# A change to a kernel

A Trainium2 kernel in raw Bass. Each change is traced through the code before it is run; then its result is given, and at the end why.

## The inputs

From the reference program:

~~~python
D_MODEL = 1024
BATCH = 1
SEQ = 1024
DEPTH = 2
DEC_BATCH = 8
DEC_SEQ = 4
PAST_LEN = 512
PAGE_SIZE = 128
N_EVEN = (DEPTH + 1) // 2
N_ODD = DEPTH // 2
RET_H = 4
RET_DK = 128
RET_DV = 128
RET_CHUNK = 128
ROPE_BASE = 10000.0
ATT_H = 4
ATT_DH = 128
ATT_BLOCK = 128
IDX_H = 8
IDX_DIM = 64
TOPK_MAX = 256
REL_BUCKETS = 32
REL_MAX_DIST = 128
POOL_WINDOWS = (2, 4, 8, 16)
POOL_GROUPS = 4
POOL_DIM = D_MODEL // 2
POOL_GC = POOL_DIM // POOL_GROUPS
POOL_PAST = 15
D_INNER = D_MODEL // 2
SSM_P = 64
SSM_H = D_INNER // SSM_P
SSM_G = 2
SSM_N = 128
CONV_W = 4
CONV_DIM = D_INNER + 2 * SSM_G * SSM_N
SSD_CHUNK = 128
FF_DIM = -(-8 * D_MODEL // (3 * 256)) * 256
EPS = 1e-6
EVEN_SPLITS = (RET_H * RET_DK, RET_H * RET_DK, RET_H * RET_DV, RET_H * RET_DV,
               ATT_H * ATT_DH, ATT_H * ATT_DH, ATT_H * ATT_DH, IDX_H * IDX_DIM, IDX_DIM, IDX_H)
EVEN_PROJ = sum(EVEN_SPLITS)
ODD_SPLITS = (POOL_DIM, D_INNER, CONV_DIM, SSM_H)
ODD_PROJ = sum(ODD_SPLITS)
~~~

The reference program's inputs, by name, type and shape:

~~~text
x_prompt: float32 [1, 1024, 1024]
x_sample: float32 [8, 4, 1024]
cache_k: float32 [1, 40, 128, 4, 128]
cache_v: float32 [1, 40, 128, 4, 128]
cache_kidx: float32 [1, 40, 128, 64]
state_ret: float32 [1, 8, 4, 128, 128]
state_pool: float32 [1, 8, 15, 512]
state_conv: float32 [1, 8, 3, 1024]
state_ssm: float32 [1, 8, 8, 64, 128]
page_table: int32 [8, 4]
norm_mix: float32 [2, 1024]
norm_ffn: float32 [2, 1024]
w_in_even: float32 [1, 1024, 4168]
w_out_even: float32 [1, 1024, 1024]
q_norm: float32 [1, 128]
k_norm: float32 [1, 128]
rel_bias: float32 [32, 4]
w_in_odd: float32 [1, 1024, 2056]
w_out_odd: float32 [1, 1024, 1024]
pool_w: float32 [1, 4, 128, 128]
pool_scale: float32 [1, 512]
conv_w: float32 [1, 4, 1024]
conv_b: float32 [1, 1024]
dt_bias: float32 [1, 8]
a_log: float32 [1, 8]
d_skip: float32 [1, 8]
ssm_norm: float32 [1, 512]
w_gate: float32 [2, 1024, 2816]
w_up: float32 [2, 1024, 2816]
w_down: float32 [2, 2816, 1024]
~~~

## The kernel

This version passes the check below. Parts that the changes do not touch are left out, as marked.

~~~python
import math
from contextlib import ExitStack
import numpy as np
import concourse.bass as bass
from concourse import mybir
F32 = mybir.dt.float32
F32R = mybir.dt.float32r
I32 = mybir.dt.int32
U32 = mybir.dt.uint32
ALU = mybir.AluOpType
ACT = mybir.ActivationFunctionType
AX = mybir.AxisListType
P = 128
D = 1024
KD = D // P
SEQ = 1024
NB, NT = 8, 4
NS = NB * NT
T = SEQ + NS
TILES = SEQ // P + 1
SMP = TILES - 1
THIRD = T // 3
H = 4
# ... lines 24 to 41 left out
EVEN_TM = 7
# ... lines 43 to 48 left out
def host_constants():
# ... lines 50 to 81 left out
    for tt in range(NT):
        new = tt - (np.arange(NS) % NT)
# ... lines 84 to 115 left out
def spread(ap, at, n):
    dims = list(ap.ap)
    dims.insert(1 + at, [0, n])
    return bass.AP(ap.tensor, ap.offset, dims)
# ... lines 120 to 123 left out
def build_program(nc, ins, outs, const_dram, place, kept):
    with ExitStack() as whole:
        g = Room()
        g.nc = nc
        g.ins, g.outs = ins, outs
        g.sems = []
        def new_semaphore(name):
            g.sems.append(nc.alloc_semaphore(name))
            return g.sems[-1]
        g.sem = new_semaphore
        g.slot_sems = lambda name, n: [new_semaphore(f"{name}{i}") for i in range(n)]
# ... lines 135 to 139 left out
        def scratch(name, shape):
            return nc.dram_tensor(name, shape, F32).ap()
        g.proj = scratch("proj", [EVEN_TM, T, 512])
        g.proj_t = scratch("proj_t", [3, P, H, T])
        g.xt_spill = scratch("xt_spill", [P, KD, T])
        g.bias_row = scratch("bias_row", [H, 384])
        g.gain = whole.enter_context(nc.sbuf_tensor("gain", [P, 4, KD], F32))
        begins = {}
        def room(stack, name, shape, dt=F32, side=None):
            left = -(-nc.sbuf_base // 32) * 32
            tile = stack.enter_context(nc.sbuf_tensor(name, shape, dt, side=side))
            begins[name] = nc.sbuf_top if side == "right" else left
            return tile
        g.room = room
# ... lines 154 to 160 left out
        with ExitStack() as even:
            with ExitStack() as att:
                with ExitStack() as normed:
# ... lines 164 to 166 left out
                    g.qd = room(att, "qd", [P, NB, 2, NT, NT])
                    g.new_keys = room(att, "new_keys", [ID, NS])
                    g.wsum = room(att, "wsum", [P, 2, NS])
                    with ExitStack() as st:
                        g.xt = room(st, "xt0", [P, KD, T])
# ... lines 172 to 174 left out
                        g.xt_spilled, g.ix_w_in = new_semaphore("xt_spilled"), g.slot_sems("ix_weights", 2)
# ... lines 176 to 180 left out
                    g.qt = room(att, "qt", [P, H, T])
                    g.kt = room(att, "kt", [P, H, T])
                    stage_project_even(g)
# ... lines 184 to 193 stand in the diff
            g.xt = room(whole, "xt", [P, KD, T])
            halves(even, "ffn0")
            f = ffn_rooms(g, 0, even)
            f.norm = deferred_norm(g, 2, "n1")
            stage_project_out(g, f, ins["w_out_even"][0], "oe", reload=True)
            f.next = deferred_norm(g, 1, "n2")
            f.next_weight = ins["w_in_odd"][0][:, ODD_XBC:ODD_XBC + P]
            stage_ffn(g, f)
        with ExitStack() as odd:
# ... lines 203 to 207 left out
            stage_project_out(g, f, ins["w_out_odd"][0], "oo", reload=False)
# ... lines 209 to 215 left out
def stage_front(g):
    nc = g.nc
    rows_in, gain_in, ident_in = g.slot_sems("rows_in", 3), g.sem("gain_in"), g.sem("ident_in")
    eps_set, root, inverted, scaled = (g.sem(f"n0_{n}") for n in ("eps", "root", "inverted", "scaled"))
    squared = g.sem("n0_squared")
    raw_turned, left_placed, right_placed = g.sem("raw_turned"), g.sem("raw_left_placed"), g.sem("raw_right_placed")
    turned, rounded, lowered = g.sem("n0_turned"), g.sem("n0_rounded"), g.sem("n0_lowered")
    w_rounded = g.sem("ix_early_rounded")
    with ExitStack() as st:
# ... lines 225 to 231 left out
        block = st.enter_context(nc.Block())
# ... lines 233 to 237 left out
        def _(sp):
            sp.dma_start(g.c("ident"), g.const_dram[:, 0:P]).then_inc(ident_in, 16)
            for t in range(TILES):
                if t >= 3:
                    sp.wait_ge(scaled, t - 2)
                    sp.wait_ge(raw_turned, 2 * (t - 2))
                src = g.ins["x_prompt"][0, t * P:(t + 1) * P, :] if t < SMP else \
                    g.ins["x_sample"].rearrange("b t d -> (b t) d")
                sp.dma_start(ring[0:rows(t), t % 3, :], src).then_inc(rows_in[t % 3], 16)
                if t == 0:
                    sp.dma_start(gain[:, :], g.ins["norm_mix"][0].partition_broadcast(P)).then_inc(gain_in, 16)
# ... lines 249 to 258 stand in the diff
            for p in range(2):
                width = index_width(INDEX_ORDER[p])
                pool.wait_ge(g.ix_w_in[p], 16)
                part = slice(0, KD * width)
                pool.tensor_copy(g.ix_wh[:, p, part], g.ix_w[:, p, part]).then_inc(w_rounded, 1)
                pool.wait_ge(w_rounded, p + 1)
                pool.tensor_tensor(g.ix_wl[:, p, part], g.ix_w[:, p, part], g.ix_wh[:, p, part].bitcast(F32),
                                   ALU.subtract).then_inc(g.ix_w_split, 1)
        @block.tensor
        def _(pe):
            def raw(t):
                pe.wait_ge(rows_in[t % 3], 16 * (t // 3 + 1))
                for half, free in ((0, left_placed), (1, right_placed)):
# ... lines 272 to 278 left out
            def normed(t):
                pe.wait_ge(scaled, t + 1)
                for half in range(2):
# ... lines 282 to 288 left out
                    last.then_inc(turned, 1)
# ... lines 290 to 296 left out
        def _(act):
            def measure(t):
                n = rows(t)
                act.wait_ge(rows_in[t % 3], 16 * (t // 3 + 1))
                act.activation(waste[0:n, :], ring[0:n, t % 3, :], ACT.Square, scale=D ** -0.5,
                               accum_out=mean[0:n, t:t + 1]).then_inc(squared, 1)
                act.wait_ge(squared, t + 1)
                act.activation(inverse[0:n, t:t + 1], mean[0:n, t:t + 1], ACT.Sqrt, bias=eps[0:n, :]
                               ).then_inc(root, 1)
            act.wait_ge(eps_set, 1)
            for t in range(TILES + 1):
                if t < TILES:
                    measure(t)
                if t >= 1:
                    for half in range(2):
                        act.wait_ge(turned, 2 * (t - 1) + half + 1)
                        act.copy(turned_half(g.hh, t - 1, half), bank(4 + (2 * (t - 1) + half) % 4, t - 1)
                                 ).then_inc(rounded, 1)
                if t < TILES:
                    act.wait_ge(raw_turned, 2 * t + 1)
                    act.copy(turned_half(g.xt, t, 0), bank(2 * (t % 2), t)).then_inc(left_placed, 1)
        @block.vector
        def _(dve):
            dve.wait_ge(gain_in, 16)
            for t in range(TILES + 1):
                if t < TILES:
# ... lines 323 to 326 left out
                    if t >= 2:
                        dve.wait_ge(turned, 2 * (t - 1))
# ... lines 329 to 338 left out
                if t < TILES:
                    dve.wait_ge(raw_turned, 2 * t + 2)
                    dve.tensor_copy(turned_half(g.xt, t, 1), bank(2 * (t % 2) + 1, t)).then_inc(right_placed, 1)
# ... lines 342 to 350 left out
def stage_index(g):
# ... lines 352 to 357 left out
    spread_made, spread_read, sample_q, moved = (g.sem(f"ix_s_{n}") for n in ("spread", "read", "q", "moved"))
    chain = g.sem("ix_chain")
    LP = len(INDEX_ORDER)
    with ExitStack() as st:
# ... lines 362 to 366 left out
        freed = g.xt[:, :, :].rearrange("p k n -> p (k n)")
# ... lines 368 to 375 left out
        key_rows = g.ins["cache_kidx"][0].rearrange("n p d -> (n p) d")
        block = st.enter_context(nc.Block())
        units = [(t, h) for t in range(2, SMP) for h in range(IH)]
        def unit_bank(n):
# ... lines 380 to 385 stand in the diff
            sp.wait_ge(high_made, 1)
            sp.dma_start(second, kwt[0:ID, :]).then_inc(second_in, 16)
            sp.wait_ge(kw_copied, 3)
            sp.dma_start(g.outs["kidx_prompt"][0, 0].rearrange("(t p) d -> p t d", p=P), kw[:, 0:SMP, 0:ID]
                         ).then_inc(stored, 16)
            sp.dma_start(g.outs["kidx_sample"][0].rearrange("b t d -> (b t) d"), kw[0:NS, SMP, 0:ID]
                         ).then_inc(stored, 16)
            sp.wait_ge(sample_q, 2)
            with nc.allow_non_contiguous_dma("the samples' queries, to the other half of the partitions"):
                sp.dma_start(g.qd[ID:2 * ID, :, 0, :, :], g.qd[0:ID, :, 0, :, :]).then_inc(moved, 16)
                sp.dma_start(g.qd[0:ID, :, 1, :, :], g.qd[ID:2 * ID, :, 1, :, :]).then_inc(moved, 16)
            sp.wait_ge(moved, 32)
            sp.wait_ge(stored, 32)
        @block.gpsimd
        def _(pool):
            for n, (w, l) in enumerate((("norm_mix", 0), ("norm_mix", 1), ("norm_ffn", 0), ("norm_ffn", 1))):
                with nc.allow_non_contiguous_dma("a vector of 1024 across the partitions"):
                    pool.dma_start(g.gain[:, n, :], g.ins[w][l].rearrange("(k p) -> p k", p=P)).then_inc(gains_in, 16)
            with nc.allow_non_contiguous_dma("a small table"):
                pool.wait_ge(g.xt_spilled, 16 * KD)
                pool.dma_start(table, g.ins["page_table"].rearrange("b n -> (b n)").partition_broadcast(P)
                               ).then_inc(table_in, 16)
            pool.wait_ge(gains_in, 64)
            pool.wait_ge(table_in, 16)
            pool.wait_ge(g.rest_in, 16)
            pool.tensor_scalar(ids, table, float(PAGE), g.c("page_row"), ALU.mult, ALU.add
                               ).then_inc(ids_ready, 1)
            pool.wait_ge(ids_ready, 1)
            for page in range(NB * NPAGE):
                if page % 7 == 0:
                    pool.wait_ge(projected, page // 7 + 1)
                pool.indirect_dma_start(out=g.index_pages[:, page, :], out_offset=None, in_=key_rows,
                                        in_offset=bass.IndirectOffsetOnAxis(ap=ids[:, page:page + 1], axis=0)
                                        ).then_inc(g.pages_in, 16)
# ... lines 420 to 464 left out
        def _(act):
# ... lines 466 to 470 left out
            act.wait_ge(g.xt_spilled, 16 * KD)
# ... lines 472 to 499 left out
        def _(dve):
            done = [0]
            def link(op):
                done[0] += 1
                op.then_inc(chain, 1)
                dve.wait_ge(chain, done[0])
# ... lines 506 to 546 left out
            for par in range(2):
# ... lines 548 to 550 left out
                dve.tensor_tensor(g.qd[half, :, par, :, :], high, low_part, ALU.add).then_inc(sample_q, 1)
# ... lines 552 to 594 left out
def stage_project_even(g):
    nc = g.nc
    N = EVEN_TM * TILES
# ... lines 598 to 601 left out
    NA = 2 * TILES
    raw_in, w_rounded, w_split, first_split = (g.slot_sems("pe_raw_in", RAW), g.sem("pe_rounded"), g.sem("pe_split"),
                                               g.sem("pe_first_split"))
# ... lines 605 to 610 stand in the diff
    q_gain_made, bias_made, bias_read, bias_out = (g.sem(f"pe_{n}") for n in
                                                   ("q_gain", "bias_made", "bias_read", "bias_out"))
    found, replaced = g.sem("pe_found"), g.sem("pe_replaced")
    heads_in, keys_in, gate_in = g.slot_sems("pe_heads_in", 3), g.slot_sems("pe_keys_in", 2), g.slot_sems("pe_gate_in", 2)
# ... lines 615 to 618 left out
    sample_in, s0_in, laid, rs_scored, rs_masked, kb_made, s_kv, s_added, s_decayed = (
        g.sem(f"rt_s_{n}") for n in ("in", "state_in", "laid", "scored", "masked", "made", "kv", "added", "decayed"))
    s_turned, s_placed, s_scored, s_rectified, s_summed, s_read = (
        g.sem(f"pe_s_{n}") for n in ("turned", "placed", "scored", "rectified", "summed", "read"))
    with ExitStack() as st:
# ... lines 624 to 629 stand in the diff
        og = g.room(st, "pe_og", [P, OG, 512])
        r_ms = g.room(st, "pe_r_ms", [P, TILES * H])
        ms = g.room(st, "pe_ms", [P, NA * H])
# ... lines 633 to 635 left out
        rb = g.room(st, "pe_rb", [32, H])
        in_kt, in_qt = (x[:, :, :].rearrange("p h n -> p (h n)") for x in (g.kt, g.qt))
# ... lines 638 to 643 left out
        tables = in_qt[:, 0:g.const_dram.shape[1] - g.kept]
# ... lines 645 to 651 left out
        qz = in_kt[:, 1792:2816].rearrange("p (h b i) -> p h b i", h=H, b=NB)
# ... lines 653 to 655 left out
        block = st.enter_context(nc.Block())
# ... lines 657 to 676 left out
        def wait_split(engine, s):
            if s >= KD:
                engine.wait_ge(w_split, KD // 2 + s - KD + 1)
            else:
                engine.wait_ge((w_split, first_split)[s % 2], s // 2 + 1)
# ... lines 682 to 690 left out
        def _(sp):
# ... lines 692 to 699 left out
            sp.dma_start(tables, g.const_dram[:, g.kept:]).then_inc(tables_in, 16)
            for s in range(RAW, KD):
                load(s)
            with nc.allow_non_contiguous_dma("small tables"):
                sp.dma_start(rb[:, :], g.ins["rel_bias"]).then_inc(small_in, 16)
                sp.dma_start(q_gain[:, :], g.ins["q_norm"][0].rearrange("(p o) -> p o", o=1)).then_inc(small_in, 16)
                sp.dma_start(k_gain[:, :], g.ins["k_norm"][0].partition_broadcast(P)).then_inc(small_in, 16)
# ... lines 707 to 719 left out
            def retention_step(n):
                if n == FIRST_SCORES + 2:
                    sp.wait_ge(bias_out, 16)
# ... lines 723 to 747 left out
                if n == CHUNK + TILES + 1:
# ... lines 749 to 753 left out
                            sp.wait_ge(stored[(b * TILES + SMP) % OUT], stored_by(b * TILES + SMP))
                        sp.dma_start(buf, g.proj[BLOCKS[b], SEQ:T, :]).then_inc(sample_in, 16)
                    sp.wait_ge(r_done, 1)
                    sp.dma_start(g.outs["ret_prompt"][0, 0].rearrange("h d e -> d h e"), by_heads(R[:, SMP % 2, :])
                                 ).then_inc(state_out, 16)
                if n == CHUNK + TILES + 3:
                    sp.wait_ge(gated, SMP)
                    sp.wait_ge(state_out, 16)
                    sp.dma_start(S0.rearrange("p b (h e) -> p b h e", h=H),
                                 g.ins["state_ret"][0].rearrange("b h d e -> d b h e")).then_inc(s0_in, 16)
                if n == S_KV + 3:
# ... lines 765 to 769 left out
            for n in range(N + 3):
                mi, t = at(n)
                if mi + 1 < EVEN_TM:
# ... lines 773 to 788 left out
                if n < N and mi in (RG, RV, AV) and stores(n):
# ... lines 790 to 794 left out
                            g.outs["v_sample"][0].rearrange("b t h d -> (b t) (h d)")
                        sp.dma_start(dst, out[0:rows(t), n % OUT, :]).then_inc(stored[n % OUT], 16)
# ... lines 797 to 806 stand in the diff
        def _(pe):
            def turn(n):
# ... lines 809 to 825 left out
                last.then_inc(turned, 1)
# ... lines 827 to 899 left out
            def turn_out(c):
# ... lines 901 to 907 left out
                last.then_inc(turned, 1)
            def retention_step(n):
# ... lines 910 to 925 left out
                if n == S_OUT:
                    pe.wait_ge(rs_masked, 1)
                    pe.wait_ge(laid, 1)
# ... lines 929 to 970 left out
        def _(act):
            def high(s):
# ... lines 973 to 979 left out
                act.copy(wh[:, s % WS, :], raw[:, s % RAW, :]).then_inc(w_rounded, 1)
            def wait_out(n):
# ... lines 982 to 987 left out
                if mi in (AK, AQ):
                    act.wait_ge(turned, turn_of(p) + 1)
# ... lines 990 to 1013 left out
            def turned_to_ft(i, bank, t):
                act.wait_ge(turned, i + 1)
# ... lines 1016 to 1018 left out
            def turn_copy(n):
# ... lines 1020 to 1023 left out
                act.wait_ge(turned, i + 1)
# ... lines 1025 to 1030 left out
                else:
# ... lines 1032 to 1034 left out
                    act.activation(g.qt[:, :, cols], src, ACT.Copy, scale=q_gain[:, 0:1]).then_inc(t_copied, 1)
# ... lines 1036 to 1058 left out
            def measure_out(c):
                r, part = slice(0, rows(c)), r_ms[0:rows(c), c * H:(c + 1) * H]
                act.wait_ge(made, c + 1)
                if c >= OG:
                    act.wait_ge(turned, 2 * TILES + c - OG + 1)
# ... lines 1064 to 1111 left out
        def _(pool):
            def rotate(n):
# ... lines 1114 to 1116 left out
                if n >= FT:
                    pool.wait_ge(turned, n - FT + 1)
# ... lines 1119 to 1132 left out
            def gain(n):
# ... lines 1134 to 1136 left out
                pool.tensor_tensor(x, x, spread(k_gain[r, :], 0, H), ALU.mult).then_inc(gained, 1)
# ... lines 1138 to 1153 left out
            def retention_step(n):
# ... lines 1155 to 1157 left out
                if n == S_SCORES - 1:
# ... lines 1159 to 1162 left out
                    last.then_inc(laid, 1)
# ... lines 1164 to 1188 left out
        def _(dve):
# ... lines 1190 to 1192 left out
            def link(op):
                done[0] += 1
                op.then_inc(r_chain, 1)
                dve.wait_ge(r_chain, done[0])
# ... lines 1197 to 1210 left out
            def carry(c):
                new, old = R[:, (c + 1) % 2, :], R[:, c % 2, :]
# ... lines 1213 to 1215 left out
                if c == 0:
                    dve.tensor_copy(new, g.ps[:, KV, :]).then_inc(state, 1)
                else:
                    dve.wait_ge(state, c)
                    dve.tensor_tensor(new, g.ps[:, KV, :], old, ALU.add).then_inc(state, 1)
# ... lines 1221 to 1224 left out
            def duties(n):
# ... lines 1226 to 1239 left out
                if n == S_SCORES:
                    dve.wait_ge(rs_scored, 1)
                    dve.tensor_tensor(ss, g.ps[0:NS, SCORE, 0:H * NS].rearrange("p (h i) -> p h i", h=H),
                                      spread(g.c("upper_s")[0:NS, :], 0, H), ALU.mult).then_inc(rs_masked, 1)
# ... lines 1244 to 1265 left out
def gather_pages(g, pool, name, b, arrived):
    slot = page_slot(name, b)
    for p in range(NPAGE):
        n = b * NPAGE + p
        pool.indirect_dma_start(out=g.pages[:, slot, p, :], out_offset=None,
                                in_=g.ins[name][0].rearrange("n p h d -> (n p) (h d)"),
                                in_offset=bass.IndirectOffsetOnAxis(ap=g.ids[:, n:n + 1], axis=0)
                                ).then_inc(arrived, 16)
def stage_attention_prompt(g):
    nc = g.nc
    logits, summed, negated, powered, total, scaled = (g.sem(f"at_{n}") for n in
                                                       ("logits", "masked", "negated", "powered", "total", "scaled"))
    turned, copied, made, placed = (g.sem(f"at_{n}") for n in ("turned", "copied", "made", "placed"))
# ... lines 1279 to 1281 left out
    with ExitStack() as st:
        best = g.room(st, "at_best", [P, 8])
        lg = g.room(st, "at_logits", [P, 3, SEQ])
        pt = g.room(st, "at_probs_t", [P, 2, SMP, P])
        near = g.room(st, "at_near", [P, 2 * P])
# ... lines 1287 to 1294 stand in the diff
        @block.sync
        def _(sp):
# ... lines 1297 to 1312 stand in the diff
            pool.wait_ge(ids_ready, 1)
            for b in range(HELD):
                gather_pages(g, pool, "cache_k", b, g.k_in[b])
# ... lines 1316 to 1318 left out
        def _(pe):
            def logit(n):
# ... lines 1321 to 1324 left out
                for c, lo, hi in spans((t + 1) * P):
                    blocks = [(j, x) for j, x in ((t - 1, 0), (t, 1)) if lo <= j * P < hi and j >= 0]
                    for x, (j, which) in enumerate(blocks):
                        pe.matmul(g.ps[:, b0 + c, j * P - lo:(j + 1) * P - lo], g.c("flip"),
                                  g.hank[:, h, which * P:(which + 1) * P], start=(x == 0), stop=False,
                                  skip_group_check=True)
                    last = pe.matmul(g.ps[:, b0 + c, 0:hi - lo], g.qt[:, h, t * P:(t + 1) * P], g.kt[:, h, lo:hi],
                                     start=not blocks, stop=True, skip_group_check=True)
                last.then_inc(logits, 1)
            def turn(n, m):
                t, h = units[n]
                pe.wait_ge(scaled, n + 1)
                for j0 in range(0, t + 1, 4):
# ... lines 1338 to 1342 left out
                    last.then_inc(turned, 1)
                    m += 1
            def values(n):
                t, h = units[n]
                if n >= 2:
                    pe.wait_ge(placed, n - 1)
                pe.wait_ge(copied, banks(n + 1))
                if h == 0:
                    pe.wait_ge(va_in[t], 16)
                for j in range(t + 1):
# ... lines 1353 to 1359 stand in the diff
                    logit(n + 1)
                if n >= 2:
# ... lines 1362 to 1365 left out
        def _(act):
            def drain(n, m):
                t, h = units[n]
                if n >= 2:
                    act.wait_ge(made, n - 1)
                for j0 in range(0, t + 1, 4):
                    nb = min(4, t + 1 - j0)
                    act.wait_ge(turned, m + 1)
                    act.copy(pt[:, n % 2, j0:j0 + nb, :].rearrange("p j i -> p (j i)"), g.ps[:, 4 + m % 2, 0:nb * P]
                             ).then_inc(copied, 1)
                    m += 1
            for n in range(len(units) + 1):
                if n < len(units):
                    keys = (units[n][0] + 1) * P
                    act.wait_ge(negated, n + 1)
                    act.activation(lg[:, n % 3, 0:keys], lg[:, n % 3, 0:keys], ACT.Exp, bias=stat[:, n % 3, 1:2],
                                   accum_out=stat[:, n % 3, 2:3]).then_inc(powered, 1)
                if n >= 1:
                    drain(n - 1, banks(n - 1))
        @block.vector
        def _(dve):
# ... lines 1387 to 1389 left out
            def mask(n):
# ... lines 1391 to 1394 left out
                dve.wait_ge(logits, n + 1)
                if n >= 3:
                    dve.wait_ge(turned, banks(n - 2))
# ... lines 1398 to 1409 left out
            def place(n):
                t, h = units[n]
                dve.wait_ge(made, n + 1)
                dve.tensor_copy(g.ht[:, H + h, t * P:(t + 1) * P], g.ps[:, 6 + n % 2, 0:P]).then_inc(placed, 1)
            choose = chooser(g, dve, best, found, replaced)
            for n in range(len(units) + 2):
# ... lines 1416 to 1418 left out
                    choose(SMP, n - FIRST, n - FIRST + 1)
                if 1 <= n <= len(units):
# ... lines 1421 to 1439 stand in the diff
        ptz_own = bass.AP(ptz.tensor, ptz.offset, [list(ptz.ap[0]), [NPAGE * P + H * NT, NB], [P, NPAGE],
                                                   [1, H * NT]])
# ... lines 1442 to 1455 stand in the diff
                    pool.wait_ge(turned, H * (before + 1))
                else:
                    pool.wait_ge(made, before - NB + 1)
                if n < NB:
                    gather_pages(g, pool, "cache_k", n, k_in[n])
                else:
# ... lines 1462 to 1468 stand in the diff
                pe.matmul(g.ps[:, bank, 0:hi - lo], g.c("row_bht")[0:NS, :], g.score_s[:, lo:hi],
                          start=False, stop=False, skip_group_check=True)
            for b in range(NB):
                pe.wait_ge(k_in[b], 16 * NPAGE)
                for h in range(H):
                    n = b * H + h
                    if n >= 4:
                        pe.wait_ge(placed, n - 3)
# ... lines 1477 to 1479 left out
                    last.then_inc(turned, 1)
                band = slice(32 * (b // 2), 32 * (b // 2) + 32)
                pe.wait_ge(placed, H * (b + 1))
                for h in range(H):
                    lhs = qz[:, b, h, :, :, :].rearrange("p a h t -> p (a h t)")
# ... lines 1485 to 1488 left out
                last.then_inc(logits, 1)
# ... lines 1490 to 1506 left out
        def _(act):
            for n in range(NB * H):
                b, h = n // H, n % H
                act.wait_ge(turned, n + 1)
                if b >= 2:
                    act.wait_ge(logits, b - 1)
                act.copy(kts[:, b % 2, h, :], g.ps[:, n % 4, :]).then_inc(placed, 1)
            act.wait_ge(negated, 1)
            act.activation(lg[:, :], lg[:, :], ACT.Exp, bias=stat[:, 1:2], accum_out=stat[:, 2:3]
                           ).then_inc(powered, 1)
        @block.vector
        def _(dve):
            done = [0]
            def link(op):
# ... lines 1521 to 1536 stand in the diff
            link(dve.tensor_reduce(stat[:, 0:1], lg[:, :], AX.X, ALU.max))
            dve.tensor_scalar(stat[:, 1:2], stat[:, 0:1], -1.0, None, ALU.mult).then_inc(negated, 1)
            dve.memset(ptz, 0.0).then_inc(ptz_cleared, 1)
            dve.wait_ge(powered, 1)
            link(dve.reciprocal(stat[:, 3:4], stat[:, 2:3]))
# ... lines 1542 to 1550 left out
            dve.tensor_copy(g.ht[:, H:2 * H, SEQ:T].rearrange("p h (b t) -> p h b t", b=NB),
                            bass.AP(turned_out.tensor, turned_out.offset,
                                    [list(turned_out.ap[0]), [P + NT, H], [H * NT, NB], [1, NT]]))
def stage_project_out(g, f, weight, tag, reload):
# ... lines 1555 to 1557 left out
    w_in, w_rounded, w_split = g.slot_sems(f"{tag}_weights", 2), g.sem(f"{tag}_w_rounded"), g.sem(f"{tag}_w_split")
    rounded, split, low_read = g.sem(f"{tag}_rounded"), g.sem(f"{tag}_split"), g.sem(f"{tag}_low_read")
    squares, total = g.ht[:, SQUARES, :], g.ht[:, TOTAL, :]
    with ExitStack() as st:
# ... lines 1562 to 1566 left out
        block = st.enter_context(nc.Block())
        @block.sync
        def _(sp):
            for m in range(KD):
                if m >= 2:
                    sp.wait_ge(w_split, m - 1)
                sp.dma_start(w[:, m % 2, :].rearrange("p (k n) -> p k n", k=KD),
                             weight[:, m * P:(m + 1) * P].rearrange("(k p) n -> p k n", p=P)
                             ).then_inc(w_in[m % 2], 16)
                if m in (2, 3):
                    kind = "GU"[m - 2]
                    sp.wait_ge(split, m - 1)
                    sp.dma_start(f.raw[kind].rearrange("p (k n) -> p k n", k=KD),
                                 f.source[kind][:, 0:P].rearrange("(k p) n -> p k n", p=P)
                                 ).then_inc(f.raw_in[kind], 16)
        @block.gpsimd
        def _(pool):
            if reload:
                for k in range(KD):
                    pool.dma_start(g.xt[:, k, :], g.xt_spill[:, k, :]).then_inc(x_in, 16)
        @block.tensor
        def _(pe):
            def one(m, lhs, rhs, k, first, final):
                for c in range(3):
                    last = pe.matmul(g.ps[:, 4 * (m % 2) + c, 0:THIRD], lhs[:, m % 2, k * P:(k + 1) * P],
                                     rhs[:, k, c * THIRD:(c + 1) * THIRD], start=first, stop=final)
                return last
            for m in range(KD):
                pe.wait_ge(w_split, m + 1)
                if m >= 2:
                    pe.wait_ge(added, m - 1)
                if m == KD - 1:
                    for k in range(KD):
                        last = one(m, wh, low_in, k, k == 0, False)
                    last.then_inc(low_read, 1)
                for k in range(KD):
                    if m == 0:
                        pe.wait_ge(split, k + 1)
                    one(m, wh, high_in, k, k == 0 and m < KD - 1, False)
                    if m < KD - 1:
                        one(m, wh, low_in, k, False, False)
                    last = one(m, wl, high_in, k, False, k == KD - 1)
                last.then_inc(made, 1)
        @block.scalar
        def _(act):
# ... lines 1612 to 1620 left out
            for m in range(1, KD):
                high(m)
                if m in (3, 4):
                    kind = "GU"[m - 3]
                    act.wait_ge(f.raw_in[kind], 16)
                    act.copy(f.wh[kind][:, :], f.raw[kind]).then_inc(f.rounded[kind], 1)
# ... lines 1627 to 1668 left out
def deferred_norm(g, which, tag):
    n = Room()
    squared, summed, spread_out, rooted = (g.sem(f"{tag}_{x}") for x in ("squared", "added", "spread", "rooted"))
# ... lines 1672 to 1675 left out
    def high(act, k):
        act.activation(g.hh[:, k, :], g.xt[:, k, :], ACT.Copy, scale=gain[:, k:k + 1]).then_inc(n.rounded, 1)
# ... lines 1678 to 1681 left out
    def square(act, k, sq):
        if k >= slots:
            act.wait_ge(summed, k - slots + 1)
        act.activation(sq[:, k % slots, :], g.xt[:, k, :], ACT.Square).then_inc(squared, 1)
# ... lines 1686 to 1713 left out
def ffn_rooms(g, layer, stack):
    f = Room()
    f.layer, f.tag, f.name, f.next = layer, f"f{layer}", f"ffn{layer}", None
    f.raw_in, f.rounded, f.split, f.made = (dict(zip("GUD", g.slot_sems(f"{f.tag}_{n}", 3)))
# ... lines 1718 to 1725 left out
    f.raw = {k: g.ht[:, n, 0:1024] for n, k in enumerate("GUD")}
    return f
def stage_ffn(g, f):
# ... lines 1729 to 1733 left out
    raw, wh, wl, hidh, hidl = f.raw, f.wh, f.wl, f.hidh, f.hidl
    lifted, silu, scaled, joined, hid_high, hid_low, added = (
        g.sem(f"{tag}_{n}") for n in ("lifted", "silu", "scaled", "joined", "hid_high", "hid_low", "added"))
    with ExitStack() as st:
# ... lines 1738 to 1740 left out
        block = st.enter_context(nc.Block())
# ... lines 1742 to 1857 left out
        def _(pool):
            pool.memset(eps[:, :], EPS).then_inc(norm.eps_set, 1)
        @block.scalar
        def _(act):
            def high(kind, x, first=False):
# ... lines 1863 to 1865 left out
                act.copy(wh[kind][:, :], raw[kind]).then_inc(rounded[kind], 1)
# ... lines 1867 to 1871 left out
            def hid(par, half, f):
                act.wait_ge(joined, f + 1)
                act.copy(hidh[:, par, half, :], prod).then_inc(hid_high, 1)
# ... lines 1875 to 1994 left out
def stage_store(g):
    nc = g.nc
    turned, copied, stored = g.sem("out_turned"), g.sem("out_copied"), g.slot_sems("out_stored", 4)
    with ExitStack() as st:
        ring = g.room(st, "out_rows", [P, 4, 512])
        block = st.enter_context(nc.Block())
        @block.tensor
        def _(pe):
            for n in range(2 * TILES):
                t, half = n // 2, n % 2
                if n >= 4:
                    pe.wait_ge(copied, n - 3)
                for k in range(4):
                    last = pe.transpose(g.ps[0:rows(t), n % 4, k * P:(k + 1) * P],
                                        g.xt[:, 4 * half + k, t * P:t * P + rows(t)], g.c("ident"))
                last.then_inc(turned, 1)
        @block.vector
        def _(dve):
            for n in range(2 * TILES):
                t = n // 2
                dve.wait_ge(turned, n + 1)
                if n >= 4:
                    dve.wait_ge(stored[n % 4], 16 * (n // 4))
                dve.tensor_copy(ring[0:rows(t), n % 4, :], g.ps[0:rows(t), n % 4, :]).then_inc(copied, 1)
        @block.sync
        def _(sp):
            for n in range(2 * TILES):
                t, half = n // 2, n % 2
                sp.wait_ge(copied, n + 1)
                dst = g.outs["y_prompt"][0, t * P:(t + 1) * P, half * 512:(half + 1) * 512] if t < SMP else \
                    g.outs["y_sample"].rearrange("b t d -> (b t) d")[:, half * 512:(half + 1) * 512]
                sp.dma_start(dst, ring[0:rows(t), n % 4, :]).then_inc(stored[n % 4], 16)
            for slot in range(4):
                sp.wait_ge(stored[slot], 16 * len(range(slot, 2 * TILES, 4)))
# ... lines 2029 to 2052 left out
def stage_odd_project(g, norm, first_weights):
# ... lines 2054 to 2060 left out
    w_in, w_rounded, w_split = g.slot_sems("op_weights", 4), g.sem("op_rounded"), g.sem("op_split")
    hist_in, hist_turned, hist_placed = g.sem("op_hist_in"), g.sem("op_hist_turned"), g.sem("op_hist_placed")
    cleared, u_cleared, spilled = g.sem("op_cleared"), g.sem("op_u_cleared"), g.sem("op_spilled")
# ... lines 2064 to 2068 left out
    dt_turned, dt_abs, dt_exp, dt_one, dt_log = (g.sem(f"op_dt_{n}") for n in ("turned", "abs", "exp", "one", "log"))
    u_turned, u_copied, u_stored, diff = (g.sem(f"op_u_{n}") for n in ("turned", "copied", "stored", "diff"))
# ... lines 2071 to 2076 left out
    with ExitStack() as st:
# ... lines 2078 to 2100 left out
        block = st.enter_context(nc.Block())
        def raw(m):
# ... lines 2103 to 2111 left out
        def _(sp):
# ... lines 2113 to 2119 left out
            for k in range(KD):
                sp.dma_start(g.xt_spill[:, k, :], g.xt[:, k, :]).then_inc(spilled, 16)
            sp.dma_start(hu, g.ins["state_pool"][0].rearrange("b r c -> (b r) c")).then_inc(hist_in, 16)
            sp.dma_start(hx, g.ins["state_conv"][0].rearrange("b r c -> (b r) c")).then_inc(hist_in, 16)
            with nc.allow_non_contiguous_dma("vectors across the partitions"):
                for j in range(CW):
                    sp.dma_start(taps[:, :, j], g.ins["conv_w"][0][j].rearrange("(k p) -> p k", p=P)).then_inc(taps_in, 16)
# ... lines 2127 to 2148 left out
        def _(pool):
            pool.memset(g.eps[:, :], EPS).then_inc(norm.eps_set, 1)
            pool.memset(g.xb[:, :, 0:CW - 1], 0.0).then_inc(padded, 1)
            pool.wait_ge(made, 6)
            pool.memset(g.xtm[:, SMP, :], 0.0)
            pool.memset(g.btm[:, SMP, :], 0.0)
            pool.memset(g.dt[:, SMP, :], 0.0).then_inc(cleared, 1)
            pool.wait_ge(w_split, 3)
            pool.memset(g.up[:, :, 0:PPAST], 0.0).then_inc(u_cleared, 1)
            pool.wait_ge(tail_copied, MT)
            pool.dma_start(g.outs["conv_prompt"][0, 0], tail[0:CW - 1, :]).then_inc(tail_stored, 16)
            for t in range(1, NT):
                first = CW - 1 + (CW - 1 + t) * NB
                pool.dma_start(g.outs["conv_sample"][0][:, t - 1, :], tail[first:first + NB, :]).then_inc(tail_stored, 16)
            pool.wait_ge(tail_stored, 16 * NT)
            pool.wait_ge(moved, 1)
            pool.wait_ge(copied, 3 * (ZF - 1))
            pool.memset(g.z[:, SMP, :], 0.0).then_inc(z_cleared, 1)
# ... lines 2167 to 2359 left out
        def _(dve):
            done = [0]
            def link(op):
                done[0] += 1
                op.then_inc(chain, 1)
                dve.wait_ge(chain, done[0])
# ... lines 2366 to 2497 left out
def stage_ssd(g):
    nc = g.nc
    small_in, cleared, ab_made = g.sem("sd_small"), g.sem("sd_cleared"), g.sem("sd_ab")
# ... lines 2501 to 2510 left out
    s_laid, s_split, s_xw, s_up, s_new = (g.sem(f"sd_s_{n}") for n in ("laid", "split", "xw", "up", "new"))
# ... lines 2512 to 2515 left out
    with ExitStack() as st:
# ... lines 2517 to 2546 left out
        block = st.enter_context(nc.Block())
# ... lines 2548 to 2830 left out
        def _(dve):
            done = [0]
            def link(op):
                done[0] += 1
                op.then_inc(chain, 1)
                dve.wait_ge(chain, done[0])
# ... lines 2837 to 2911 left out
def kernel(**inputs):
# ... lines 2913 to 2917 left out
    arrays, ins, outs = {}, {}, {}
    for name in _INS:
        a = _np.ascontiguousarray(inputs[name])
        arrays[f"in_{name}_dram"] = a
        ins[name] = nc.dram_tensor(f"in_{name}_dram", a.shape, _mybir.dt.from_np(a.dtype), kind="ExternalInput").ap()
    place, kept, table = host_constants()
    arrays["in_tables_dram"] = table
    tables = nc.dram_tensor("in_tables_dram", table.shape, _mybir.dt.float32, kind="ExternalInput").ap()
    for name, shape in _OUTS:
        outs[name] = nc.dram_tensor(f"out_{name}_dram", shape, _mybir.dt.float32, kind="ExternalOutput").ap()
# ... lines 2928 to 2930 left out
~~~

## The check

Each version is built for the chip and then run in the instruction-level simulator with its race detector on. The run must end, and the outputs must be finite and agree with the reference within bounds. A version can fail by a data race, a semaphore race, a deadlock, NaN or inf, wrong values, a read of memory that it has not written, or a refusal by the build. The simulator fills memory that was never written with NaN and refuses most reads of bytes that still belong to an earlier tile.

## Change 1, to the kernel above

~~~diff
--- before.py
+++ after.py
@@ -184,10 +184,13 @@
                 g.ht = room(even, "ht_even", [P, KD, T], F32, "right")
                 free_semaphores(g)
                 with ExitStack() as kv:
+                    g.hank_home = room(kv, "hank_home", [P, H, 256])
                     g.va = room(kv, "va", [P, TILES, 512])
-                    g.hank = room(kv, "hank", [P, H, 256])
                     g.pages = room(kv, "pages", [P, HELD, NPAGE, 512])
                     g.ids = room(kv, "page_rows", [P, NB * NPAGE], I32)
+                    g.qz = room(kv, "as_qz", [P, NB, H, 2, H, NT])
+                    g.rb = room(kv, "as_rb", [P, H])
+                    g.rbt = room(kv, "as_rbt", [P, NB, H, NT])
                     stage_attention_prompt(g)
                     stage_attention_sample(g)
             free_semaphores(g)
@@ -249,10 +252,6 @@
                 if t in (4, 6):
                     load_index_weights(g, sp, t // 2 - 2)
             sp.dma_start(g.cst[:, P:g.kept], g.const_dram[:, P:g.kept]).then_inc(g.rest_in, 16)
-            sp.wait_ge(left_placed, TILES)
-            sp.wait_ge(right_placed, TILES)
-            for k in range(KD):
-                sp.dma_start(g.xt_spill[:, k, :], g.xt[:, k, :]).then_inc(g.xt_spilled, 16)
         @block.gpsimd
         def _(pool):
             pool.memset(eps[:, :], EPS).then_inc(eps_set, 1)
@@ -380,6 +379,8 @@
             return 2 * ((n + 2) % 4)
         @block.sync
         def _(sp):
+            for k in range(KD):
+                sp.dma_start(g.xt_spill[:, k, :], g.xt[:, k, :]).then_inc(g.xt_spilled, 16)
             for p in range(2, LP):
                 sp.wait_ge(g.ix_w_split, p - 1)
                 load_index_weights(g, sp, p)
@@ -605,6 +606,7 @@
     projected, used, copied = g.sem("pe_projected"), g.sem("pe_used"), g.sem("pe_copied")
     stored = g.slot_sems("pe_stored", OUT)
     tables_in, small_in, eps_set = g.sem("pe_tables"), g.sem("pe_small"), g.sem("pe_eps")
+    hank_in = g.sem("pe_hank_in")
     chain, rotated, rot_stored = g.sem("pe_chain"), g.sem("pe_rotated"), g.slot_sems("pe_rot_stored", FT)
     turned, t_copied, ft_stored = g.sem("pe_turned"), g.sem("pe_t_copied"), g.slot_sems("pe_ft_stored", FT)
     squared, root, inverted, gained = (g.sem(f"pe_{n}") for n in ("squared", "root", "inverted", "gained"))
@@ -624,6 +626,7 @@
         raw = g.room(st, "pe_raw", [P, RAW, 512])
         wh = g.room(st, "pe_wh", [P, WS, 512], F32R)
         wl = g.room(st, "pe_wl", [P, WS, 512], F32R)
+        g.hank = raw[:, 0:2, :].rearrange("p s n -> p (s n)").rearrange("p (h n) -> p h n", h=H)
         out = g.room(st, "pe_out", [P, OUT, 512])
         ft = g.room(st, "pe_ft", [P, FT, H, P])
         best = g.room(st, "pe_best", [P, 8])
@@ -797,10 +800,16 @@
                 if n == FIRST_SCORES:
                     sp.wait_ge(bias_read, 1)
                     sp.dma_start(g.bias_row, row).then_inc(bias_out, 16)
+                if n == N - 3:
+                    sp.wait_ge(bias_out, 16)
+                    wait_split(sp, EVEN_TM * KD - 4)
+                    wait_split(sp, EVEN_TM * KD - 3)
+                    sp.dma_start(g.hank, bass.AP(g.bias_row.tensor, 0, [[1, P], [384, H], [1, 256]])).then_inc(hank_in, 16)
             for slot in range(OUT):
                 sp.wait_ge(stored[slot], stored_by(N - OUT + (slot - N) % OUT))
             for slot in range(FT):
                 sp.wait_ge(ft_stored[slot], 16 * (3 * TILES // FT))
+            sp.wait_ge(hank_in, 16)
             sp.wait_ge(bias_out, 16)
             sp.wait_ge(state_out, 16 * (NB + 1))
         @block.tensor
@@ -1287,8 +1296,9 @@
         stat = g.room(st, "at_stat", [P, 3, 4])
         table = g.room(st, "at_tab", [P, NB * NPAGE], I32)
         block = st.enter_context(nc.Block())
+        cleared, rb_in = g.sem("as_cleared"), g.sem("as_rb_in")
         near_ready, table_in, ids_ready = g.sem("at_near"), g.sem("at_table"), g.sem("at_ids")
-        hank_in, va_in, ret_in = g.sem("at_hank_in"), g.slot_sems("at_va_in", TILES), g.sem("at_ret_in")
+        va_in, ret_in = g.slot_sems("at_va_in", TILES), g.sem("at_ret_in")
         g.k_in = g.slot_sems("at_k_in", NB)
         def banks(n):
             return sum(-(-(t + 1) // 4) for t, h in units[:n])
@@ -1297,16 +1307,18 @@
             with nc.allow_non_contiguous_dma("a small table"):
                 sp.dma_start(table[:, :], g.ins["page_table"].rearrange("b n -> (b n)").partition_broadcast(P)
                              ).then_inc(table_in, 16)
-            sp.dma_start(g.hank[:, :, :], bass.AP(g.bias_row.tensor, 0, [[1, P], [384, H], [1, 256]])
-                         ).then_inc(hank_in, 16)
             for t in range(TILES):
                 sp.dma_start(g.va[0:rows(t), t, :], g.proj[BLOCKS[AV], t * P:t * P + rows(t), :]).then_inc(va_in[t], 16)
             for h in range(H):
                 sp.dma_start(g.ht[:, h, :], g.proj_t[RET, :, h, :]).then_inc(ret_in, 16)
+            with nc.allow_non_contiguous_dma("small tables"):
+                for t in range(NT):
+                    sp.dma_start(g.rb[32 * t:32 * t + 32, :], g.ins["rel_bias"]).then_inc(rb_in, 16)
             sp.wait_ge(va_in[SMP], 16)
             sp.wait_ge(ret_in, 16 * H)
         @block.gpsimd
         def _(pool):
+            pool.memset(g.qz[:, :, :, :, :, :], 0.0).then_inc(cleared, 1)
             pool.wait_ge(table_in, 16)
             pool.tensor_scalar(g.ids[:, :], table[:, :], float(PAGE), g.c("page_row"), ALU.mult, ALU.add
                                ).then_inc(ids_ready, 1)
@@ -1353,7 +1365,6 @@
                     last = pe.matmul(g.ps[:, 6 + n % 2, 0:P], g.va[:, j, h * P:(h + 1) * P], pt[:, n % 2, j, :],
                                      start=(j == 0), stop=(j == t))
                 last.then_inc(made, 1)
-            pe.wait_ge(hank_in, 16)
             logit(0)
             for n in range(len(units) + 2):
                 if n + 1 < len(units):
@@ -1421,19 +1432,26 @@
                     finish(n - 1)
                 if n >= 2:
                     place(n - 2)
+                if n == 2:
+                    dve.wait_ge(rb_in, 64)
+                    dve.tensor_tensor(g.rbt[:, :, :, :], spread(spread(g.rb[:, :], 0, NB), 2, NT),
+                                      spread(spread(g.c("t_of"), 0, H), 0, NB), ALU.mult)
+                    dve.wait_ge(cleared, 1)
+                if 2 <= n < 2 + H:
+                    for par in range(2):
+                        new = g.qt[:, n - 2, SEQ:T].rearrange("p (b a t) -> p b a t", a=2, t=NT)[:, :, par, :]
+                        dve.tensor_copy(
+                            g.qz[:, :, n - 2, par, n - 2, :].rearrange("p (b a) t -> p b a t", a=2)[:, :, par, :], new)
 def stage_attention_sample(g):
     nc = g.nc
-    cleared, rb_in = g.sem("as_cleared"), g.sem("as_rb_in")
     k_in, v_in = g.k_in, g.slot_sems("as_v_in", NB)
-    laid, turned, placed, logits = (g.sem(f"as_{n}") for n in ("laid", "turned", "placed", "logits"))
+    turned, placed, logits = (g.sem(f"as_{n}") for n in ("turned", "placed", "logits"))
     masked, negated, powered, scaled = (g.sem(f"as_{n}") for n in ("masked", "negated", "powered", "scaled"))
     p_turned, p_placed, made, chain = (g.sem(f"as_{n}") for n in ("p_turned", "p_placed", "made", "chain"))
     ptz_cleared, out_read, out_turned = g.sem("as_ptz_cleared"), g.sem("as_out_read"), g.sem("as_out_turned")
     with ExitStack() as st:
         kts = g.room(st, "as_kt", [P, 2, H, PAST])
-        qz = g.room(st, "as_qz", [P, NB, H, 2, H, NT])
-        rb = g.room(st, "as_rb", [P, H])
-        rbt = g.room(st, "as_rbt", [P, NB, H, NT])
+        qz, rbt = g.qz, g.rbt
         lg = g.room(st, "as_logits", [P, KEYS])
         ptn = g.room(st, "as_ptn", [NS, P])
         ptz = kts[:, :, :, :].rearrange("p a h n -> p (a h n)").rearrange("p (b c r) -> p b c r", b=NB, c=NPAGE)
@@ -1442,14 +1460,8 @@
         ov = g.room(st, "as_out", [P, 512])
         stat = g.room(st, "as_stat", [P, 4])
         block = st.enter_context(nc.Block())
-        @block.sync
-        def _(sp):
-            with nc.allow_non_contiguous_dma("small tables"):
-                for t in range(NT):
-                    sp.dma_start(rb[32 * t:32 * t + 32, :], g.ins["rel_bias"]).then_inc(rb_in, 16)
         @block.gpsimd
         def _(pool):
-            pool.memset(qz[:, :, :, :, :, :], 0.0).then_inc(cleared, 1)
             for n in range(HELD, 2 * NB):
                 before = n - HELD
                 if before < NB:
@@ -1462,7 +1474,6 @@
                     gather_pages(g, pool, "cache_v", n - NB, v_in[n - NB])
         @block.tensor
         def _(pe):
-            pe.wait_ge(laid, 1)
             for (bank, lo, hi) in ((4, 0, PAST), (5, PAST, KEYS)):
                 pe.matmul(g.ps[:, bank, 0:hi - lo], rbt[:, :, :, :].rearrange("p b h t -> p (b h t)"),
                           g.c("bias_s")[:, lo:hi], start=True, stop=False, skip_group_check=True)
@@ -1521,16 +1532,6 @@
                 done[0] += 1
                 op.then_inc(chain, 1)
                 dve.wait_ge(chain, done[0])
-            dve.wait_ge(rb_in, 64)
-            link(dve.tensor_tensor(rbt[:, :, :, :], spread(spread(rb[:, :], 0, NB), 2, NT),
-                                   spread(spread(g.c("t_of"), 0, H), 0, NB), ALU.mult))
-            dve.wait_ge(cleared, 1)
-            for par in range(2):
-                for h in range(H):
-                    new = g.qt[:, h, SEQ:T].rearrange("p (b a t) -> p b a t", a=2, t=NT)[:, :, par, :]
-                    last = dve.tensor_copy(
-                        qz[:, :, h, par, h, :].rearrange("p (b a) t -> p b a t", a=2)[:, :, par, :], new)
-            last.then_inc(laid, 1)
             dve.wait_ge(logits, NB)
             link(dve.tensor_copy(lg[:, 0:PAST], g.ps[:, 4, :]))
             link(dve.tensor_copy(lg[:, PAST:KEYS], g.ps[:, 5, 0:NS]))
~~~

### Trace

1. Hunks in order.
 - kv rooms: `hank_home` [P,4,256] comes first, the `hank` room goes, and `qz`, `rb`, `rbt` are added.
 - Front: the eight `xt_spill` DMAs and the two `placed` waits leave SP.
 - Index: the same DMAs head the SP list.
 - Project-even: semaphore `hank_in`; `g.hank` becomes a view of `raw` slots 0 and 1; a DMA is issued at n == N-3; a final wait is added.
 - Prompt: `hank_in`, its DMA and PE's wait go. `rb` loads, the `qz` memset, and the DVE building of `rbt` and `qz` come in.
 - Sample: the local rooms, the SP list, the memset, `laid` and the DVE building go.

2. Is `g.hank` a legal view? `raw[:, 0:2, :]` has slots 512 apart with 512 elements each, so `p (s n)` merges to 1024. Splitting by h=4 gives [P,4,256], step 256. The DMA source `[[1, P], [384, H], [1, 256]]` has the same shape; its highest element in a row is 127+255=382, below 384. The destination is SBUF with dim 0 the 128 partitions, and PE later reads F32 from SBUF as before. Shapes and operands agree.

3. Do those bytes survive until PE reads them in the next stage? `raw` is the room printed at line 624, directly under `with ExitStack() as st:`, so it takes the left base as it stands after `qt` and `kt`. When `st` and `normed` close, `ht_even` goes to the right. `hank_home` is then the first left room of `kv`. Its size is 4·256·4 = 4096 bytes; `raw` slots 0 and 1 are 2·512·4 = 4096 bytes. If the left base is the same, the placeholder covers exactly the hank bytes and `va` begins beyond them. The sides of the `normed` rooms (lines 164 to 166) are left out. However, `qd`, `qt` and `kt` of `att` are opened while `normed` is open and outlive it, so a left-hand `normed` room would break the stack order. On the printed lines the addresses coincide. Nothing writes `hank_home` under its own name, and the read uses the old handle; the bytes themselves were filled by the DMA.

4. Who last uses `raw` slots 0 and 1? Act's copy reads `raw[:, s % RAW, :]`, and s runs to 7·8-1 = 55. RAW is in left-out lines; the waits name s=52 and 53, which are slots 0 and 1 exactly when RAW is 4. Then 54 and 55 fall in slots 2 and 3. `wait_split(52)` gives `w_split >= 4+52-8+1 = 49`; 53 gives 50. Increments: four from the even s below 8, then one each, so s=52 supplies number 49. The split needs both `raw` and the rounded copy, so act's read is over by then too. The write after read is closed by those two waits. Whether a later sample buffer also lies in `raw` is in left-out lines.

5. Can SP block for ever at n = 60? N = 63. Trip 60 is mi=6, t=6, whose own products need splits up to number 52, so 49 and 50 come without anything SP issues later; the guard `mi + 1 < EVEN_TM` shows that weights are fetched one matrix ahead. `bias_out` needs the `bias_row` store at `n == FIRST_SCORES`, which stands above in the same loop. FIRST_SCORES is unprinted. A value above 60 would hang. However, the printed steps go out to CHUNK+TILES+3 = CHUNK+12 and the loop ends at n=65, so retention must be under way by 53; first scores after 60 do not fit that. No cycle shows.

6. Does PE see hank without its own wait? SP ends project-even with `sp.wait_ge(hank_in, 16)`, so the DMA's full 16 has arrived before SP leaves the block; as the Trainium skill's DMA page states, only the full increment means that all data landed. The order then rests on the block's end joining the engines. That joining is also relied on by `stage_store`, whose PE reads `g.xt` with no first wait. The Trainium skill does not describe the block's end.

7. Spill: could `g.xt` be unfinished or overwritten early? The writers are act (`left_placed`) and DVE (`right_placed`) in front, now followed by the block's end instead of two waits. The overwriters in index are gated as printed: act has `act.wait_ge(g.xt_spilled, 16 * KD)` and Pool waits 128 before it writes `table`. The old spill was waited for nowhere in the printed front lines, so its reads could run on into index, and these waits already had to cover them. The DMAs now head SP's list with no wait before them, so 128 is always reached. Eight DMAs on one semaphore are safe when the wait is for the full total.

8. New DVE work in prompt: trips n=0 and 1 do nothing. At n=2, `rb_in >= 64` matches four DMAs of 16, issued by SP with no wait ahead. Then `rbt` is written: rb [P,4] spreads to [P,8,4,4], as does `t_of`, all in SBUF starting at partition 0, so the different-quadrant hang in the Vector page does not arise. `cleared >= 1` follows Pool's first instruction. At n=2 h is 0, at n=3 h is 1, at n=5 h is 3, and n=6 skips.

9. Do the `qz` copies collide? Destination `[:, :, h, par, h, :]` viewed as (b a) takes four b of parity `par`, each [P,4,4]; the source takes 32 columns as 4·2·4. Eight copies hit disjoint cells, each after the memset. `rbt` and `qz` are read by no one in the prompt block, so no same-engine chain is needed. `qt` sample columns are only read there.

10. Could the new kv rooms overlap live data? They reuse in part addresses of project-even's rooms, whose stores are awaited by SP (`stored`, `ft_stored`), as is the load of hank (`hank_in`). Growth during prompt is 4096+512 plus a small `rb`, about 4.6 KiB; HELD and other rooms are unprinted, so the total cannot be formed.

11. Removed waits: `laid` had PE as its waiter and DVE as its setter; both go. `link` counts `done` itself, so dropping a link keeps `chain` consistent. `cleared` and `rb_in` are made in prompt and are no longer used in the shown sample lines. PE's first matmul on `rbt`, and later `qz`, now depend on the prompt block's end, with DVE's writes over twenty-odd trips earlier. Semaphores: prompt gains one net and sample loses three; project-even adds one, and its total is unprinted.

12. Weighing: no certain fault is met. The riskiest access is PE's read of `g.hank` through the closed `raw`. It is closed for bytes by `g.hank_home` being first in `kv`, and for order by `sp.wait_ge(hank_in, 16)`. What remains is unprinted: a second tenant of `raw`, space, and the builder's treatment of the old handle. The forecast is a pass.

Verdict before the run: it passes the check (chance of passing: 75 in 100).

### Result

The version passed the check. It also gave the right result on a Trainium2 chip.

## Why change 1 passed

A near version deadlocked:

~~~text
DeadlockException: Deadlock detected!
simulate(): machine quiescent with 24 timeline(s) still parked — deadlock:
  core 0 I-1959: parked on SemWait { wait: SyncWait { sync_type: semaphore, id: 149, ant_name: Some("pe_split"), wait_mode: sem_ge_imm, wait_value: Some(49), wait_reg: None }, receive_overhead_ns: 0 }
  core 0 I-3570: parked on SemWait { wait: SyncWait { sync_type: semaphore, id: 203, ant_name: Some("rt_s_state_in"), wait_mode: sem_ge_imm, wait_value: Some(16), wait_reg: None }, receive_overhead_ns: 12 }
[cut]
~~~

From that version to this one:

~~~diff
--- before.py
+++ after.py
@@ -761,7 +761,4 @@
                                  ).then_inc(state_out, 16)
                 if n == CHUNK + TILES + 3:
-                    wait_split(sp, EVEN_TM * KD - 4)
-                    wait_split(sp, EVEN_TM * KD - 3)
-                    sp.dma_start(g.hank, bass.AP(g.bias_row.tensor, 0, [[1, P], [384, H], [1, 256]])).then_inc(hank_in, 16)
                     sp.wait_ge(gated, SMP)
                     sp.wait_ge(state_out, 16)
@@ -804,4 +801,9 @@
                     sp.wait_ge(bias_read, 1)
                     sp.dma_start(g.bias_row, row).then_inc(bias_out, 16)
+                if n == N - 3:
+                    sp.wait_ge(bias_out, 16)
+                    wait_split(sp, EVEN_TM * KD - 4)
+                    wait_split(sp, EVEN_TM * KD - 3)
+                    sp.dma_start(g.hank, bass.AP(g.bias_row.tensor, 0, [[1, P], [384, H], [1, 256]])).then_inc(hank_in, 16)
             for slot in range(OUT):
                 sp.wait_ge(stored[slot], stored_by(N - OUT + (slot - N) % OUT))
~~~

The easiest place to break is SP's wait for splits 52 and 53 before the bias table goes into `raw` slots 0 and 1. SP also issues the weight loads and the `S0` load, so it must not wait for a split that depends on a DMA still behind it on its own queue. That rule follows from the code and the message.

The near version waited inside `if n == CHUNK + TILES + 3:`, ahead of the `S0` DMA. Its run shows a park on `pe_split` at 49, the value `wait_split` gives for s=52 (4+52-8+1). I-1959 is likely SP. I-3570 is parked on `rt_s_state_in` at 16, which, in the printed lines, only the `S0` DMA raises. Whether split 49 lacked its weight load or was itself behind I-3570 the message does not say; `CHUNK` and the splitting lines are not printed.

The passing version waits at `if n == N - 3:`, trip 60. There `mi + 1 < EVEN_TM` no longer holds for the last matrix, and the passing run shows the `S0` load no longer blocked.

The bytes hold because `hank_home` reserves the 4096 bytes of those two slots, and `sp.wait_ge(hank_in, 16)` lands the DMA before SP leaves the block. Both the simulator and a chip run gave the right result.

The trace in hindsight. The forecast was right. Step 5 decided it: at trip 60, splits 49 and 50 "come without anything SP issues later". It did not name the `S0` load, which SP also issues and which the near version's wait held back.

Step 4 is false in "exactly when RAW is 4": 52 is also a multiple of 2, so RAW = 2 puts s=52 and 53 in slots 0 and 1 as well, and then 54 and 55 too. Step 10's "about 4.6 KiB" is 4096+512+16 = 4624 bytes, 4.5 KiB.

Steps 3, 4, 5 and 10 rested on left-out lines: the sides of the `normed` rooms, RAW, FIRST_SCORES and `CHUNK`, and the space total. Step 11's "twenty-odd trips" assumes the unprinted `units`. The result settles, for this run, the doubts about a second tenant of `raw`, space and the old handle.

To carry over. When a wait is added to a queue that also issues loads, check that each of that queue's own DMAs on which its increment depends, directly or through another engine's wait, is issued earlier on that queue.
